# A change to a kernel

A Trainium2 kernel in raw Bass. Each change is traced through the code before it is run; then its result is given, and at the end why.

## The inputs

From the reference program:

~~~python
D_MODEL = 1024
BATCH = 1
SEQ = 256
DEPTH = 1
N_HEADS = 16
N_KV_GROUPS = 4
HEADS_PER_GROUP = N_HEADS // N_KV_GROUPS
D_QK = 96
D_V = 64
CMP_BLOCK = 32
CMP_STRIDE = 16
CMP_HIDDEN = 256
SLC_BLOCK = 64
SLC_TOPN = 16
SLC_QUERY_BLOCK = 64
WINDOW = 512
WIN_QUERY_BLOCK = 128
ATTN_SCALE = D_QK ** -0.5
FORCE_BONUS = 1e6
N_BUCKETS = 32
MAX_DISTANCE = 128
CONV_CHANNELS = D_MODEL
CONV_WIDTH = 31
PEER_HEADS = 8
PEER_NKEYS = 128
PEER_EXPERTS = PEER_NKEYS * PEER_NKEYS
PEER_DQ = 256
PEER_TOPK = 16
PEER_TOKEN_BLOCK = 128
Q_COLS = N_HEADS * D_QK
K_COLS = N_KV_GROUPS * D_QK
V_COLS = N_KV_GROUPS * D_V
NSA_GATE_COLS = 3 * N_HEADS
GLU_COLS = 2 * CONV_CHANNELS
MERGE_COLS = 2 * D_MODEL
IN_SPLITS = (Q_COLS, K_COLS, K_COLS, K_COLS, V_COLS, V_COLS, V_COLS, NSA_GATE_COLS, GLU_COLS, MERGE_COLS)
IN_COLS = sum(IN_SPLITS)
NORM_EPS = 1e-6
NEG_INF = -1e30
kernel_name = 'hybrid_nsa_conformer_peer_block'
~~~

The reference program's inputs, by name, type and shape:

~~~text
x: float32 [1, 256, 1024]
c: float32 [1, 1024]
w_ada: float32 [1, 1024, 6144]
b_ada: float32 [1, 6144]
g_pre_mix: float32 [1, 1024]
g_post_mix: float32 [1, 1024]
g_pre_ffn: float32 [1, 1024]
g_post_ffn: float32 [1, 1024]
rel_table: float32 [32, 16]
w_in: float32 [1, 1024, 7600]
cmp_w1k: float32 [1, 3072, 256]
cmp_w2k: float32 [1, 256, 96]
cmp_pos_k: float32 [1, 32, 96]
cmp_w1v: float32 [1, 2048, 256]
cmp_w2v: float32 [1, 256, 64]
cmp_pos_v: float32 [1, 32, 64]
w_attn_out: float32 [1, 1024, 1024]
conv_w: float32 [1, 31, 1, 1024]
conv_b: float32 [1, 1024]
conv_ln_g: float32 [1, 1024]
conv_ln_b: float32 [1, 1024]
w_conv_out: float32 [1, 1024, 1024]
w_out: float32 [1, 1024, 1024]
peer_wq: float32 [1, 1024, 2048]
peer_subkeys: float32 [1, 8, 2, 128, 128]
peer_u: float32 [1, 16384, 1024]
peer_v: float32 [1, 16384, 1024]
~~~

## The kernel

This version passes the check below. Parts that the changes do not touch are left out, as marked.

~~~python
from contextlib import ExitStack
import numpy as np
import concourse.bass as bass
from concourse import mybir
F32 = mybir.dt.float32
I32 = mybir.dt.int32
U32 = mybir.dt.uint32
ALU = mybir.AluOpType
ACT = mybir.ActivationFunctionType
AX = mybir.AxisListType.X
P = 128
D = 1024
DT = D // P
SEQ = 256
TT = SEQ // P
HEADS = 16
GROUPS = 4
REP = HEADS // GROUPS
DQK = 96
DV = 64
CMP_L = 32
CMP_ST = 16
NCMP = SEQ // CMP_ST - 1
NBLK = SEQ // CMP_ST
NFAR = (P - CMP_L) // CMP_ST + 1
NCG = GROUPS * NBLK - 1
HID = 256
SCALE = DQK ** -0.5
BUCKETS = 32
MAXDIST = 128
TAPS = 31
PADT = TAPS - 1
PH = 8
NK = 128
TOPK = 16
NE = PH * TOPK
REV = 2 * SEQ - 1
COPIES = 16
EPS = 1e-6
NEG = -1e30
RING = 8
ROUND = 8
CH = 4
CPT = NE // CH
HU = 1
SEG = HU * TOPK // CH
UNITS = TT * CPT // SEG
T_GLU, T_MERGE, T_QUAD, T_VC, T_V, T_CO, T_AO, T_OUT, T_WQ, TILES = 0, 16, 32, 53, 55, 63, 71, 79, 87, 103
BLK = P - DQK
EVACS = [1] * T_QUAD + [2] * (T_VC - T_QUAD) + [4] * (T_V - T_VC)
T_REV, T_W1 = 28, T_V
M_FIRST = 8
SOON, SLOTS, LATE = 9, 16, 56
DEEP = 4
C_BADA, C_GPM, C_GOM, C_GPF, C_GOF, C_CB, C_LG, C_LB, C_CW = 0, 48, 56, 64, 72, 80, 88, 96, 104
NCOLS = C_CW + TAPS * DT
VHALF = (2 * GROUPS * DV + 3 * HEADS) // 2
def row_places():
    order, place, before, seen = list(range(SOON)), [], [], {}
    for n in range(TT * NE):
        if n == LATE:
            order = list(range(SOON, SLOTS)) + order
        s = order.pop(0)
        order.append(s)
        place.append(s)
        before.append(seen.get(s, (0, -1)))
        seen[s] = (before[n][0] + 1, n)
    return place, before
PLACE, BEFORE = row_places()
def landed(n):
    return 16 * (BEFORE[n][0] + 1)
class Chain:
    def __init__(self, eng, sem):
        self.eng, self.sem, self.n, self.k = eng, sem, 0, 0
    def add(self, ins):
        ins.then_inc(self.sem, 1)
        self.k += 1
        return self.n + self.k
    def link(self, ins):
        self.eng.wait_ge(self.sem, self.add(ins))
    def enter(self, i, per):
        self.base, self.per = self.n + self.k, per
        self.n, self.k = self.base + i * per, 0
    def leave(self, times):
        assert self.k == self.per, self.k
        self.n, self.k = self.base + self.per * times, 0
def build(nc, a, out):
    ctx = ExitStack()
    with ctx:
        def sb(name, shape, dt=F32):
            return ctx.enter_context(nc.sbuf_tensor(name, shape, dt))
        def sem(name):
            return ctx.enter_context(nc.semaphore(name))
# ... lines 94 to 107 left out
        V = sb("V", [P, TT, 2 * GROUPS * DV])
        gates = sb("gates", [P, TT, 3, HEADS])
        upad = upad_.rearrange("p (j t) -> p j t", j=DT)
# ... lines 111 to 122 left out
        rows = [qf[:, v * D:(v + 1) * D] for v in range(3)] + [V[:, :, :].rearrange("p a b -> p (a b)")]
# ... lines 124 to 132 left out
        S_ = pair[:, 0:D]
        S = yf.rearrange("p (u b t) -> p u b t", u=4, b=2)
        revsb = pair[0:HEADS, 0:512]
        wide = S_.rearrange("p (j t) -> p j t", j=DT)
        junk = sc[:, 0:1024]
        tmp = pair[:, D:2 * D]
        PT = arena[:, 8:12, :].rearrange("p a b -> p (a b)").rearrange("p (u k t) -> p u k t", u=2, t=512)
        scaled = [tmp, sc[:, 1024:2048]]
# ... lines 141 to 148 left out
        cols = sb("cols", [P, NCOLS])
        mod = sb("mod", [P, 48])
# ... lines 151 to 153 left out
        shift = sb("shift", [P, DT])
        A1 = sb("A1", [P, DT])
        vec4 = sb("vec4", [P, 4, DT])
        table = sb("table", [BUCKETS + 1, HEADS])
        posk = sb("posk", [P, CMP_L])
        posv = sb("posv", [P, CMP_ST])
        w2k = sb("w2k", [P, 2, DQK])
# ... lines 161 to 171 left out
        Z = sb("Z", [P, 2, 2])
        rz = sb("rz", [P, 2, 2])
        coef = sb("coef", [P, 2, 2])
        ident = sb("ident", [P, P])
        ones = sb("ones", [P, P])
# ... lines 177 to 183 left out
        EU = SEG * CH
# ... lines 185 to 199 left out
        pb = ctx.enter_context(nc.psum_tensor("pb", [P, 8, 512], F32))
# ... lines 201 to 207 left out
        ring_used, ada_used = sem("ring_used"), sem("ada_used")
# ... lines 209 to 211 left out
        a_evac, a_v, a_gk, a_hk, a_kc, a_gv, a_hv, a_vc, a_stdc, a_z = (
            sem(n) for n in ("a_evac", "a_v", "a_gk", "a_hk", "a_kc", "a_gv", "a_hv", "a_vc", "a_stdc", "a_z"))
        p_tk, p_tv, w1v_in = sem("p_tk"), sem("p_tv"), sem("w1v_in")
        a_cexp, a_exp, a_pt, a_pct, a_row, a_h2T, a_q, a_wexp = (
            sem(n) for n in ("a_cexp", "a_exp", "a_pt", "a_pct", "a_row", "a_h2T", "a_q", "a_wexp"))
        a_s = sem("a_s")
        a_turn, a_gl, a_dg = sem("a_turn"), sem("a_gl"), sem("a_dg")
        p_rev, p_xT, p_mean, p_var, p_hk, p_kc, p_hv, p_vc = (
            sem(n) for n in ("p_rev", "p_xT", "p_mean", "p_var", "p_hk", "p_kc",
                             "p_hv", "p_vc"))
        p_cs, p_s, p_t, p_ct, p_o, p_row, p_h2T, p_sc = (
            sem(n) for n in ("p_cs", "p_s", "p_t", "p_ct", "p_o", "p_row", "p_h2T",
                             "p_sc"))
        v_chain, v_xs, v_hT, v_y, v_pos, v_sq, v_yn, v_zb = (
            sem(n) for n in ("v_chain", "v_xs", "v_hT", "v_y", "v_pos", "v_sq", "v_yn", "v_zb"))
        v_cs, v_csub, v_st, v_mx, v_m, v_row, v_x2, v_h2 = (
            sem(n) for n in ("v_cs", "v_csub", "v_st", "v_mx", "v_m", "v_row", "v_x2",
                             "v_h2"))
        v_idx, v_wsub, v_cf, v_out = sem("v_idx"), sem("v_wsub"), sem("v_cf"), sem("v_out")
        row_in = [sem(f"row_in{i}") for i in range(SLOTS)]
        v_dot, p_row_used = sem("v_dot"), sem("p_row_used")
        o_done = sem("o_done")
        rev_dram = nc.dram_tensor("rev_scratch", (HEADS, COPIES, REV), F32).ap()
        def group_of(gi):
            return divmod(gi, GROUPS)
        def evacuated(n):
            return sum(EVACS[:n + 1])
        def unit_keys(n):
            tt, g = group_of(n // REP)
            return tt, g * REP + n % REP, g, n % REP, P * (tt + 1)
        NU = TT * HEADS
        block = ctx.enter_context(nc.Block())
        @block.sync
        def _(sp):
            sp.dma_start(x[:, :, :], a["x"].rearrange("(t p) d -> p t d", p=P)).then_inc(s_x, 16)
            sp.dma_start(cact, a["c"].partition_broadcast(P)).then_inc(s_c, 16)
            sp.dma_start(cols[:, :], a["cols"]).then_inc(s_cols, 16)
            for k in range(DT):
                sp.dma_start(first_ada[2 * k], a["w_ada"][k]).then_inc(ada_in[k], 16)
# ... lines 251 to 258 left out
            def load(n):
                sp.wait_ge(ring_used, n - RING + 1)
                sp.dma_start(ring[:, n % RING, :], a["w_stream"][n]).then_inc(ring_in[n % RING], 16)
# ... lines 262 to 279 left out
        def _(g):
            g_ch = Chain(g, g_chain)
            g_ch.link(nc.gpsimd.memset(table[BUCKETS:BUCKETS + 1, :], NEG))
            nc.gpsimd.memset(eps[:, :], EPS).then_inc(g_const, 1)
            nc.gpsimd.memset(ones[:, :], 1.0 / D).then_inc(g_const, 1)
            g_ch.link(nc.gpsimd.memset(ident[:, :], 0.0))
            nc.gpsimd.affine_select(out=ident[:, :], in_=ident[:, :], compare_op=ALU.not_equal, fill=1.0, base=0,
                                    pattern=[[-1, P]], channel_multiplier=1).then_inc(g_const, 1)
            nc.gpsimd.iota(iota16[:, :], pattern=[[1, TOPK]], base=0, channel_multiplier=0,
                           allow_small_or_imprecise_dtypes=True).then_inc(g_const, 1)
            nc.gpsimd.memset(tbc[:, 0, :, NFAR:NCMP], NEG).then_inc(g_rowok, 1)
            g_ch.link(nc.gpsimd.memset(rowok[:, :], 1.0))
# ... lines 292 to 294 left out
                for k in range(8):
                    g.wait_ge(ada_used, i * 8 + k - 7)
                    g.dma_start(adaw[:, k, :], a["w_ada"][i * 8 + k]).then_inc(ada_more[k], 16)
            g.wait_ge(p_hk, 1)
            g.dma_start(w1[:, 0:CMP_ST, :], a["w1v"]).then_inc(w1v_in, 16)
            g.wait_ge(rev_out, 16)
            g.wait_ge(p_hv, 1)
            for i in range(P // COPIES):
                g.dma_start(tb[i * COPIES:(i + 1) * COPIES],
                            bass.AP(rev_dram.tensor, P - 1 - i * COPIES,
                                    [[REV - 1, COPIES], [COPIES * REV, HEADS], [1, SEQ]])).then_inc(tb_in, 16)
            g.wait_ge(p_s, NU)
            g.dma_start(subk, a["subkeys"]).then_inc(sub_in, 16)
            g.wait_ge(v_st, NU)
            g.wait_ge(v_m, DT)
            for n in range(TT * NE):
                c, e = divmod(n, CH)
                if n % (SEG * CH) == 0:
                    g.wait_ge(v_idx, n // (SEG * CH) + 1)
                if n == LATE:
                    g.wait_ge(ring_used, TILES)
                    g.wait_ge(p_sc, 2 * PH)
                if BEFORE[n][0]:
                    g.wait_ge(p_row_used, BEFORE[n][1] + 1)
# ... lines 319 to 323 left out
        def _(pe):
# ... lines 325 to 333 left out
            def column_tile(bank, tile, src, ready=None):
                w = ring[:, tile % RING, :]
                pe.wait_ge(ring_in[tile % RING], 16 * (tile // RING + 1))
                for k in range(DT):
                    if ready is not None:
                        pe.wait_ge(ready, k + 1)
                    last = mm(pb[:, bank, 0:SEQ], w[:, k * P:(k + 1) * P], src[:, k, :],
                              start=(k == 0), stop=(k == DT - 1))
                last.then_inc(ring_used, 1)
            def projection(first, last):
                for n in range(first, last):
                    pe.wait_ge(a_evac, evacuated(n - (8 if n < 12 else 4)))
                    column_tile(n % 4, n, hT)
# ... lines 347 to 356 left out
            pe.wait_ge(s_oh, 16)
            mm(pb[0:HEADS, 4, :], table[:, :], ohr, start=True, stop=True).then_inc(p_rev, 1)
            projection(13, T_V)
            def token_tile(k, tile, src, banks, width):
                w = ring[:, tile % RING, :]
                pe.wait_ge(ring_in[tile % RING], 16 * (tile // RING + 1))
                for t in range(TT):
                    for hf in range(2):
                        last = mm(pb[:, banks[t] + hf, 0:width], src[:, k, t * P:(t + 1) * P],
                                  w[:, hf * width:(hf + 1) * width], start=(k == 0), stop=(k == DT - 1))
                last.then_inc(ring_used, 1)
            pe.wait_ge(a_evac, evacuated(T_V - 1))
            for k in range(DT):
                token_tile(k, T_V + k, hT, (0, 2), VHALF)
            pe.wait_ge(v_y, 2)
            for k in range(DT):
                last = mm(pb[:, 4, 0:SEQ], ones[:, :], y[:, k, :], start=(k == 0), stop=(k == DT - 1))
            last.then_inc(p_mean, 1)
            pe.wait_ge(w1_in, 128)
            pe.wait_ge(v_pos, 4)
            for l in range(CMP_L):
# ... lines 378 to 380 left out
                if l == CMP_ST - 1:
                    last.then_inc(p_hk, 1)
            last.then_inc(p_hk, 1)
            pe.wait_ge(v_sq, 1)
            for k in range(DT):
                last = mm(pb[:, 4, SEQ:2 * SEQ], ones[:, :], upad[:, k, 0:SEQ], start=(k == 0), stop=(k == DT - 1))
            last.then_inc(p_var, 1)
            def hidden_transposed(u, bank):
                for hh in range(2):
                    last = nc.tensor.transpose(pb[:, bank, hh * 64:hh * 64 + NCG], htok[:, u, hh * P:(hh + 1) * P],
                                               ident[0:NCG, 0:NCG])
                return last
# ... lines 393 to 421 left out
            def cmp_scores(gi):
                tt, g = group_of(gi)
                if gi >= 1:
                    pe.wait_ge(v_cs, gi)
                for hh in range(REP):
                    last = mm(pb[:, 4, hh * NCMP:(hh + 1) * NCMP], qT[0:DQK, g * REP + hh, tt * P:(tt + 1) * P],
                              kcT[:, g * NBLK:g * NBLK + NCMP], start=True, stop=True)
                last.then_inc(p_cs, 1)
            def cmp_transposes(gi):
                pe.wait_ge(v_pc, gi + 1)
                if gi >= 1:
                    pe.wait_ge(a_pct, gi)
                for hh in range(REP):
                    last = nc.tensor.transpose(pb[0:NCMP, 5, hh * P:(hh + 1) * P], Sc[:, hh, :], ident[:, :])
                last.then_inc(p_ct, 1)
            def scores(n):
                tt, h, g, hh, keys = unit_keys(n)
                if n >= 2:
                    pe.wait_ge(v_st, n - 1)
                mm(pb[:, n % 2, 0:2 * keys], qT[0:DQK, h, tt * P:(tt + 1) * P], kT[0:DQK, g, 1:3, 0:keys],
                   start=True, stop=True).then_inc(p_s, 1)
            def transposes(n):
                tt, h, g, hh, keys = unit_keys(n)
                pe.wait_ge(v_p, 2 * (n + 1))
                if n >= 2:
                    pe.wait_ge(a_pt, n - 1)
                for b in range(2):
                    for kb in range(tt + 1):
                        o = (b * (tt + 1) + kb) * P
                        last = nc.tensor.transpose(pb[:, 2 + n % 2, o:o + P], S[:, n % 4, b, kb * P:(kb + 1) * P],
                                                   ident[:, :])
                last.then_inc(p_t, 1)
            def values(gi):
# ... lines 455 to 461 left out
                for b in range(2):
                    for kb in range(tt + 1):
                        last = mm(o, V[:, kb, (b * GROUPS + g) * DV:(b * GROUPS + g + 1) * DV],
                                  PT[:, gi % 2, b * (tt + 1) + kb, :], start=False, stop=(b == 1 and kb == tt))
                last.then_inc(p_o, 1)
            for n in range(NU + 3):
                if n < NU:
# ... lines 469 to 475 left out
                if n >= REP + 2 and (n - 3) % REP == REP - 1:
                    values((n - 3) // REP)
            pe.wait_ge(a_pt, NU)
            pe.wait_ge(a_pct, GROUPS * TT)
            wide_bank = (0, 1, 6, 7)
            pe.wait_ge(a_o, 2 * GROUPS * TT)
            for j in range(DT):
                if j >= 4:
                    pe.wait_ge(v_m, j - 3)
                column_tile(wide_bank[j % 4], T_AO + j, hT)
            def row(v):
                pe.wait_ge(v_row, v + 1)
                if v >= 2:
                    pe.wait_ge(a_row, v - 1)
                for j in range(DT):
                    last = mm(pb[:, 2 + 2 * (v % 2) + j // 4, (j % 4) * P:(j % 4 + 1) * P], wide[:, j, :], ident[:, :],
                              start=True, stop=True)
                last.then_inc(p_row, 1)
            for v in range(2):
                row(v)
            for k in range(DT):
                token_tile(k, T_OUT + k, y, (0, 6), 512)
            for v in range(2, 4):
                row(v)
            pe.wait_ge(v_h2, TT)
            pe.wait_ge(a_row, 4)
            for j in range(DT):
                for t in range(TT):
                    o = (j % 2) * SEQ + t * P
                    last = nc.tensor.transpose(pb[:, 2 + j // 2, o:o + P], h2[:, t, j * P:(j + 1) * P], ident[:, :])
                if j % 2:
                    last.then_inc(p_h2T, 1)
            def expert_chunk(c):
                t, i = divmod(c, CPT)
                for e in range(CH):
                    n = c * CH + e
                    pe.wait_ge(row_in[PLACE[n]], landed(n))
                    pe.wait_ge(a_dg, n + 1)
                    for hf in range(2):
                        last = mm(pb[:, 4 + 2 * t + hf, :], diag[:, c % DEEP, e, :],
                                  rowat[PLACE[n]][:, D + hf * 512:D + (hf + 1) * 512],
                                  start=(i == 0 and e == 0), stop=False, skip_group_check=True)
                    last.then_inc(p_row_used, 1)
            pe.wait_ge(a_h2T, 4)
            pe.wait_ge(sub_in, 16)
            def subkey_scores(m):
                pe.wait_ge(a_q, m + 1)
                if m >= 2:
                    pe.wait_ge(a_s, m - 1)
                for t in range(TT):
                    last = mm(pb[:, 2 + m % 2, t * NK:(t + 1) * NK], query[:, m % 4, t * P:(t + 1) * P],
                              subk[:, m, :], start=True, stop=True)
                last.then_inc(p_sc, 1)
            def query_columns(m):
                if m >= 2:
                    pe.wait_ge(a_q, m - 1)
                column_tile(m % 2, T_WQ + m, h2T)
# ... lines 533 to 548 left out
        def _(act):
# ... lines 550 to 562 left out
            def evac(n, dst, func):
                act.wait_ge(ring_used, max(n + 1, ROUND))
                fn(dst, pb[:, n if n < ROUND else n % 4, 0:SEQ], func).then_inc(a_evac, 1)
            for n in range(T_MERGE):
# ... lines 567 to 571 left out
                if n == 13:
                    act.wait_ge(p_rev, 1)
                    fn(revsb, pb[0:HEADS, 4, :], ACT.Copy).then_inc(a_rev, 1)
            for n in range(T_MERGE, T_QUAD):
                evac(n, sig[:, n - T_MERGE, :], ACT.Sigmoid)
            def head_columns(quad, i):
                if quad < GROUPS:
                    return qT[:, quad * REP + i, :]
                return kT[:, i, quad - GROUPS, :]
            for n in range(T_QUAD, T_VC):
                quad, i = divmod(n - T_QUAD, 3)
                act.wait_ge(ring_used, n + 1)
                fn(head_columns(quad, i)[0:DQK, :], pb[0:DQK, n % 4, 0:SEQ], ACT.Copy).then_inc(a_evac, 1)
                fn(head_columns(quad, 3)[i * BLK:(i + 1) * BLK, :], pb[DQK:P, n % 4, 0:SEQ], ACT.Copy).then_inc(a_evac, 1)
            for n in range(T_VC, T_V):
                act.wait_ge(ring_used, n + 1)
                for hf in range(2):
                    for to in range(2):
                        fn(vcT[to * DV:(to + 1) * DV, 2 * (n - T_VC) + hf, :], pb[hf * DV:(hf + 1) * DV, n % 4, 0:SEQ],
                           ACT.Copy).then_inc(a_evac, 1)
            act.wait_ge(ring_used, T_CO)
            for t in range(TT):
                fn(V[:, t, 0:VHALF], pb[:, 2 * t, 0:VHALF], ACT.Copy).then_inc(a_v, 1)
                fn(V[:, t, VHALF:512], pb[:, 2 * t + 1, 0:512 - VHALF], ACT.Copy).then_inc(a_v, 1)
            for t in range(TT):
                fn(gates[:, t, :, :], pb[:, 2 * t + 1, 512 - VHALF:VHALF], ACT.Sigmoid).then_inc(a_v, 1)
            act.wait_ge(p_hk, 2)
            fn(htok[:, 0, :], pb[0:NCG, 5, 0:HID], ACT.Gelu_apprx_tanh).then_inc(a_gk, 1)
            act.wait_ge(p_var, 1)
            fn(stdc[:, :], pb[:, 4, SEQ:2 * SEQ], ACT.Sqrt, bias=eps[:, :]).then_inc(a_stdc, 1)
            act.wait_ge(p_tk, 1)
            fn(hidk[:, :, 0:NCG], pb[:, 6, 0:P].rearrange("p (a b) -> p a b", a=2)[:, :, 0:NCG],
               ACT.Copy).then_inc(a_hk, 1)
            act.wait_ge(v_yn, 1)
            for j in range(DT):
                fn(y[:, j, :], y[:, j, :], ACT.Silu, scale=cols[:, C_LG + j:C_LG + j + 1],
                   bias=cols[:, C_LB + j:C_LB + j + 1]).then_inc(a_z, 1)
            act.wait_ge(p_kc, 1)
            fn(kcT[:, :], pb[0:DQK, 6, 256:256 + NCG], ACT.Copy).then_inc(a_kc, 1)
            act.wait_ge(p_hv, 1)
            fn(htok[:, 1, :], pb[0:NCG, 7, 0:HID], ACT.Gelu_apprx_tanh).then_inc(a_gv, 1)
# ... lines 613 to 617 left out
            def exps(n):
                tt, h, g, hh, keys = unit_keys(n)
                act.wait_ge(v_mx, n + 1)
                for b in range(2):
                    fn(S[:, n % 4, b, 0:keys], S[:, n % 4, b, 0:keys], ACT.Exp, bias=nm[:, n % 2, b:b + 1],
                       accum_out=Z[:, n % 2, b:b + 1]).then_inc(a_exp, 1)
            def probabilities_out(n):
                tt, h, g, hh, keys = unit_keys(n)
                gi = n // REP
                act.wait_ge(p_t, n + 1)
                if gi >= 2 and hh == 0:
                    act.wait_ge(p_o, gi - 1)
                fn(PT[:, gi % 2, 0:2 * (tt + 1), hh * P:(hh + 1) * P],
                   pb[:, 2 + n % 2, 0:2 * P * (tt + 1)].rearrange("p (k t) -> p k t", t=P), ACT.Copy).then_inc(a_pt, 1)
            def attention_out(gi):
                tt, g = group_of(gi)
                act.wait_ge(p_o, gi + 1)
                o = pb[0:DV, 6 + gi % 2, :].rearrange("p (a b t) -> p a b t", b=2, t=P)
                for odd in range(2):
                    fn(hT[odd * DV:(odd + 1) * DV, 2 * g:2 * g + 2, tt * P:(tt + 1) * P], o[:, :, odd, :],
                       ACT.Copy).then_inc(a_o, 1)
            for n in range(NU + 4):
                gi = n // REP
                if n < NU:
                    exps(n)
                    if n % REP == 0:
                        act.wait_ge(v_csub, gi + 1)
                        fn(Sc[:, :, :], Sc[:, :, :], ACT.Exp).then_inc(a_cexp, 1)
                if 2 <= n < NU + 2:
                    probabilities_out(n - 2)
                if n < NU and n % REP == 3:
                    act.wait_ge(p_ct, gi + 1)
                    if gi >= 2:
                        act.wait_ge(p_o, gi - 1)
                    fn(PcT[0:NCMP, gi % 2, :], pb[0:NCMP, 5, :], ACT.Copy).then_inc(a_pct, 1)
                if n >= REP + 3 and (n - 4) % REP == REP - 1:
                    attention_out((n - 4) // REP)
            def row(v):
                act.wait_ge(p_row, v + 1)
                fn(rows[v], pb[:, 2 + 2 * (v % 2):4 + 2 * (v % 2), :].rearrange("p a b -> p (a b)"),
                   ACT.Copy).then_inc(a_row, 1)
            for v in range(2):
                row(v)
            act.wait_ge(ring_used, T_WQ)
            act.wait_ge(p_row, 2)
            for t in range(TT):
                if t:
                    act.wait_ge(v_sc, 1)
                fn(junk, pb[:, 6 * t:6 * t + 2, :].rearrange("p a b -> p (a b)"), ACT.Square,
                   accum_out=ss[:, 2 + t:3 + t]).then_inc(a_ss, 1)
                act.wait_ge(a_ss, TT + t + 1)
            fn(std[:, 2:4], ss[:, 2:4], ACT.Sqrt, scale=1.0 / D, bias=eps[:, :]).then_inc(a_std, 1)
            for v in range(2, 4):
                row(v)
            for t in range(TT):
                act.wait_ge(v_x2, t + 1)
                fn(junk, x[:, t, :], ACT.Square, accum_out=ss[:, 4 + t:5 + t]).then_inc(a_ss, 1)
                act.wait_ge(a_ss, 2 * TT + t + 1)
            fn(std[:, 4:6], ss[:, 4:6], ACT.Sqrt, scale=1.0 / D, bias=eps[:, :]).then_inc(a_std, 1)
            for b in range(4):
                act.wait_ge(p_h2T, b + 1)
                fn(h2T[:, 2 * b:2 * b + 2, :], pb[:, 2 + b, :].rearrange("p (a t) -> p a t", a=2),
                   ACT.Copy).then_inc(a_h2T, 1)
            def unit_exp(k):
                act.wait_ge(v_wsub, k + 1)
                fn(wgt[:, SEG * k:SEG * (k + 1), :], wgt[:, SEG * k:SEG * (k + 1), :], ACT.Exp).then_inc(a_wexp, 1)
            def coefficients(c):
                b = c % DEEP
                act.wait_ge(v_dot, (c + 1) * CH)
                fn(gl[:, b, :], dot[:, b, :], ACT.Gelu_apprx_tanh).then_inc(a_gl, 1)
                act.wait_ge(v_cf, c + 1)
                if c >= DEEP:
                    act.wait_ge(p_row_used, (c - DEEP + 1) * CH)
                for s in range(CH):
                    fn(diag[:, b, s, :], ident[:, :], ACT.Copy, scale=cf[:, b, s:s + 1]).then_inc(a_dg, 1)
            def score_out(m):
                act.wait_ge(p_sc, m + 1)
                fn(ssb[:, :, m, :], pb[:, 2 + m % 2, 0:TT * NK].rearrange("p (t k) -> p t k", t=TT),
                   ACT.Copy).then_inc(a_s, 1)
            def query_out(m):
                act.wait_ge(ring_used, T_WQ + m + 1)
                fn(query[:, m % 4, :], pb[:, m % 2, 0:SEQ], ACT.Copy).then_inc(a_q, 1)
# ... lines 700 to 709 left out
            def finish_tile(t):
                act.wait_ge(p_row_used, NE * (t + 1))
                fn(junk, pb[:, 4 + 2 * t:6 + 2 * t, :].rearrange("p a b -> p (a b)"), ACT.Square,
                   accum_out=ss[:, 6 + t:7 + t]).then_inc(a_ss, 1)
                act.wait_ge(a_ss, 3 * TT + t + 1)
                fn(std[:, 6 + t:7 + t], ss[:, 6 + t:7 + t], ACT.Sqrt, scale=1.0 / D, bias=eps[:, :]).then_inc(a_std, 1)
# ... lines 716 to 728 left out
        def _(dve):
            V_ = nc.vector
            ch = Chain(dve, v_chain)
            def ada_part(i, landed, n, w=adaw):
                for s in range(8):
                    dve.wait_ge(landed[s], n * 16 + 16)
                    V_.tensor_tensor_reduce(out=w[:, s, :], in0=w[:, s, :], in1=cact, scale=1.0, scalar=0.0,
                                            op0=ALU.mult, op1=ALU.add, accum_out=modst[:, s:s + 1]
                                            ).then_inc(ada_used, 1)
                dve.wait_ge(ada_used, i * 8 + 8)
                ch.link(V_.tensor_tensor(mod[:, bass.ds(i * 8, 8)], modst[:, :], cols[:, bass.ds(i * 8 + C_BADA, 8)], ALU.add))
# ... lines 740 to 763 left out
            with dve.Fori(0, 2) as r:
# ... lines 765 to 771 left out
                for k in range(TAPS):
                    for jj in range(4):
# ... lines 774 to 778 left out
                        else:
                            dve.wait_ge(v_chain, n - 3 + (jj if k == TAPS - 1 else 0))
                            ins = V_.scalar_tensor_tensor(out=y[:, j, :], in0=upad[:, j, k:k + SEQ], scalar=w,
                                                          in1=y[:, j, :], op0=ALU.mult, op1=ALU.add)
                        if k < TAPS - 1:
                            n = ch.add(ins)
                        elif jj == 3:
                            ins.then_inc(v_y, 1)
                dve.wait_ge(v_y, r + 1)
                ada_part(r + 3, ada_more, r + 1)
            ch.leave(2)
            ada_part(5, ada_more, 3)
            ch.add(V_.tensor_tensor(vec4[:, 0, :], mod[:, 16:24], cols[:, C_GOM:C_GOM + DT], ALU.mult))
            ch.add(V_.scalar_tensor_tensor(out=vec4[:, 1, :], in0=mod[:, 32:40], scalar=1.0,
                                           in1=cols[:, C_GPF:C_GPF + DT], op0=ALU.add, op1=ALU.mult))
            ch.add(V_.tensor_copy(vec4[:, 2, :], mod[:, 24:32]))
            ch.link(V_.tensor_tensor(vec4[:, 3, :], mod[:, 40:48], cols[:, C_GOF:C_GOF + DT], ALU.mult))
            dve.wait_ge(a_evac, evacuated(T_V - 1))
            dve.wait_ge(s_small, 64)
            dve.wait_ge(v_hT, DT)
            def blocks(v):
                return v.rearrange("p (c l) -> p c l", l=CMP_ST)
            for dst, half in ((kcA, 0), (kcB, 1)):
                V_.tensor_tensor(dst[0:DQK, :].rearrange("p (g c l) -> p g c l", g=GROUPS, l=CMP_ST),
                                 kT[0:DQK, :, 0, :].rearrange("p g (c l) -> p g c l", l=CMP_ST),
                                 posk[0:DQK, half * CMP_ST:(half + 1) * CMP_ST].unsqueeze(1).unsqueeze(1).broadcast_to(
                                     (DQK, GROUPS, NBLK, CMP_ST)), ALU.add).then_inc(v_pos, 1)
            n = GROUPS * NBLK
            V_.tensor_tensor(blocks(vcAB[0:DV, :]), blocks(vcf[0:DV, :]),
                             posv[0:DV, :].unsqueeze(1).broadcast_to((DV, n, CMP_ST)), ALU.add).then_inc(v_pos, 1)
            V_.tensor_tensor(blocks(vcAB[DV:P, 0:(n - 1) * CMP_ST]), blocks(vcf[DV:P, CMP_ST:]),
                             posv[DV:P, :].unsqueeze(1).broadcast_to((DV, n - 1, CMP_ST)), ALU.add).then_inc(v_pos, 1)
            dve.wait_ge(p_mean, 1)
            ch.link(V_.tensor_tensor(y[:, :, :], y[:, :, :],
                                     pb[:, 4, 0:SEQ].unsqueeze(1).broadcast_to((P, DT, SEQ)), ALU.subtract))
            V_.tensor_tensor(upad[:, :, 0:SEQ], y[:, :, :], y[:, :, :], ALU.mult).then_inc(v_sq, 1)
            dve.wait_ge(a_stdc, 1)
            ch.link(V_.reciprocal(stdc[:, :], stdc[:, :]))
            dve.wait_ge(v_sq, 1)
            V_.tensor_tensor(y[:, :, :], y[:, :, :], stdc[:, :].unsqueeze(1).broadcast_to((P, DT, SEQ)),
                             ALU.mult).then_inc(v_yn, 1)
            dve.wait_ge(a_v, 6)
            dve.wait_ge(g_rowok, 2)
            ch.add(V_.tensor_scalar(gates[:, 0, 0, :], gates[:, 0, 0, :], rowok[:, :], None, ALU.mult))
            for j in range(DT):
                dve.wait_ge(ring_used, T_CO + j + 1)
                V_.tensor_tensor(upad[:, j, 0:SEQ], pb[:, j % 4, 0:SEQ], sig[:, DT + j, :], ALU.mult).then_inc(v_zb, 1)
            dve.wait_ge(tb_in, 16 * (P // COPIES))
            dve.wait_ge(g_rowok, 2)
# ... lines 828 to 831 left out
            def cmp_logits(gi):
                tt, g = group_of(gi)
                dve.wait_ge(p_cs, gi + 1)
                if gi >= 1:
                    dve.wait_ge(p_ct, gi)
                V_.scalar_tensor_tensor(out=Sc[:, :, :],
                                        in0=pb[:, 4, 0:REP * NCMP].rearrange("p (h n) -> p h n", h=REP),
# ... lines 839 to 844 left out
            def logits(n):
                tt, h, g, hh, keys = unit_keys(n)
                dve.wait_ge(p_s, n + 1)
                if n >= 4:
                    dve.wait_ge(p_t, n - 3)
                V_.scalar_tensor_tensor(out=S[:, n % 4, :, 0:keys],
                                        in0=pb[:, n % 2, 0:2 * keys].rearrange("p (b t) -> p b t", b=2),
                                        scalar=SCALE,
                                        in1=tb[:, h, SEQ - keys:SEQ].unsqueeze(1).broadcast_to((P, 2, keys)),
                                        op0=ALU.mult, op1=ALU.add).then_inc(v_st, 1)
            def maxima(n):
                keys = unit_keys(n)[4]
                dve.wait_ge(v_st, n + 1)
                V_.tensor_reduce(nm[:, n % 2, :], S[:, n % 4, :, 0:keys], AX, ALU.max, negate=True).then_inc(v_mx, 1)
            def shares(n):
                tt, h, g, hh, keys = unit_keys(n)
                dve.wait_ge(a_exp, 2 * (n + 1))
                ch.link(V_.reciprocal(rz[:, n % 2, :], Z[:, n % 2, :]))
                return ch.add(V_.tensor_tensor(coef[:, n % 2, :], rz[:, n % 2, :], gates[:, tt, 1:3, h], ALU.mult))
            def gated(n, ready):
                keys = unit_keys(n)[4]
                dve.wait_ge(v_chain, ready)
                for b in range(2):
                    V_.tensor_scalar(S[:, n % 4, b, 0:keys], S[:, n % 4, b, 0:keys], coef[:, n % 2, b:b + 1], None,
                                     ALU.mult).then_inc(v_p, 1)
            def cmp_gated(gi):
                tt, g = group_of(gi)
                dve.wait_ge(a_cexp, gi + 1)
                ch.link(V_.tensor_reduce(Zc[:, :], Sc[:, :, :], AX, ALU.add))
                ch.link(V_.reciprocal(rzc[:, :], Zc[:, :]))
                ch.link(V_.tensor_tensor(coefc[:, :], rzc[:, :], gates[:, tt, 0, g * REP:(g + 1) * REP], ALU.mult))
                V_.tensor_tensor(Sc[:, :, :], Sc[:, :, :], coefc[:, :].unsqueeze(2).broadcast_to((P, REP, NCMP)),
                                 ALU.mult).then_inc(v_pc, 1)
# ... lines 878 to 889 left out
                if n < NU and n % REP == 1:
                    cmp_gated(gi)
            wide_bank = (0, 1, 6, 7)
            def row(v):
                if v:
                    dve.wait_ge(p_row, v)
                else:
                    dve.wait_ge(p_t, NU)
                V_.tensor_copy(wide, vec4[:, v, :].unsqueeze(2).broadcast_to((P, DT, P))).then_inc(v_row, 1)
            row(0)
            dve.wait_ge(p_o, GROUPS * TT)
            for j in range(DT):
                dve.wait_ge(ring_used, T_AO + j + 1)
                ch.link(V_.tensor_tensor(tmp[:, 0:SEQ], pb[:, wide_bank[j % 4], 0:SEQ], sig[:, j, :], ALU.mult))
                V_.tensor_tensor(y[:, j, :], tmp[:, 0:SEQ], upad[:, j, 0:SEQ], ALU.add).then_inc(v_m, 1)
                dve.wait_ge(v_m, j + 1)
            row(1)
            for v in range(2, 4):
                row(v)
            dve.wait_ge(ring_used, T_WQ)
            dve.wait_ge(a_row, 1)
            for t in (1, 0):
                if t == 0:
                    dve.wait_ge(a_ss, TT + 1)
                V_.tensor_tensor(scaled[t], pb[:, 6 * t:6 * t + 2, :].rearrange("p a b -> p (a b)"), rows[0],
                                 ALU.mult).then_inc(v_sc, 1)
            dve.wait_ge(v_sc, 2)
            dve.wait_ge(a_std, 2)
            ch.link(V_.reciprocal(rstd[:, 2:4], std[:, 2:4]))
            for t in range(TT):
                V_.scalar_tensor_tensor(out=x[:, t, :], in0=scaled[t], scalar=rstd[:, 2 + t:3 + t], in1=x[:, t, :],
                                        op0=ALU.mult, op1=ALU.add).then_inc(v_x2, 1)
            dve.wait_ge(a_row, 4)
            for t in range(TT):
                dve.wait_ge(v_x2, t + 1)
                V_.tensor_tensor(scaled[t], x[:, t, :], rows[1], ALU.mult).then_inc(v_sc, 1)
            dve.wait_ge(v_sc, 2 + TT)
            dve.wait_ge(a_std, 3)
            ch.link(V_.reciprocal(rstd[:, 4:6], std[:, 4:6]))
            for t in range(TT):
                V_.scalar_tensor_tensor(out=h2[:, t, :], in0=scaled[t], scalar=rstd[:, 4 + t:5 + t], in1=rows[2],
                                        op0=ALU.mult, op1=ALU.add).then_inc(v_h2, 1)
            dve.wait_ge(v_h2, TT)
            def top16(n_rows, src, work, vals, idxs):
                for m in range(n_rows):
# ... lines 935 to 977 left out
            def weights(k):
                return wgt[:, SEG * k:SEG * (k + 1), :].rearrange("p a b -> p (a b)").rearrange(
                    "p (h k) -> p h k", h=HU)
            def softmax_sum(k):
                w = weights(k)
                dve.wait_ge(a_wexp, k + 1)
                ch.link(V_.tensor_reduce(wsum[:, :], w, AX, ALU.add))
                ch.link(V_.reciprocal(wsum[:, :], wsum[:, :]))
                ch.link(V_.tensor_tensor(w, w, wsum[:, :].unsqueeze(2).broadcast_to((P, HU, TOPK)), ALU.mult))
            dve.wait_ge(g_const, 4)
            def finish_tile(t):
                dve.wait_ge(a_ss, 3 * TT + t + 1)
                ch.link(V_.tensor_tensor(scaled[1], pb[:, 4 + 2 * t:6 + 2 * t, :].rearrange("p a b -> p (a b)"),
                                         rows[3], ALU.mult))
                dve.wait_ge(a_std, 4 + t)
                ch.link(V_.reciprocal(rstd[:, 6 + t:7 + t], std[:, 6 + t:7 + t]))
                V_.scalar_tensor_tensor(out=x[:, t, :], in0=scaled[1], scalar=rstd[:, 6 + t:7 + t], in1=x[:, t, :],
                                        op0=ALU.mult, op1=ALU.add).then_inc(v_out, 1)
                dve.wait_ge(v_out, t + 1)
# ... lines 997 to 1017 left out
def bucket(dist):
    exact = BUCKETS // 2
    nf = np.maximum(dist, 1).astype(np.float32)
    big = exact + (np.log(nf / np.float32(exact)) / np.float32(np.log(MAXDIST / exact)) * np.float32(BUCKETS - exact)).astype(np.int32)
    b = np.where(dist < exact, dist, np.minimum(big, BUCKETS - 1))
    return np.where(dist < 0, BUCKETS, b)
def onehot(dist):
    return (bucket(dist)[None] == np.arange(BUCKETS + 1).reshape((-1,) + (1,) * dist.ndim)).astype(np.float32)
def column_tiles(w, width):
    n = w.shape[1] // width
    t = np.zeros((n, P, DT, P), w.dtype)
    t[:, :, :, 0:width] = w.reshape(DT, P, n, width).transpose(2, 1, 0, 3)
    return t.reshape(n, P, D)
def rows128(v):
    return np.concatenate([v, np.zeros((P - v.shape[0],) + v.shape[1:], v.dtype)], axis=0)
def kernel(**inputs):
# ... lines 1034 to 1054 left out
    def col(v):
        return v.reshape(-1, P).T
    cols = np.concatenate([col(f[n][0]) for n in ("b_ada", "g_pre_mix", "g_post_mix", "g_pre_ffn", "g_post_ffn",
                                                  "conv_b", "conv_ln_g", "conv_ln_b")]
                          + [f["conv_w"][0, :, 0, :].reshape(TAPS, DT, P).transpose(2, 1, 0).reshape(P, -1)], axis=1)
# ... lines 1060 to 1078 left out
    for name, v in arrays.items():
        v = np.ascontiguousarray(v)
        feed[f"in_{name}"] = v
        aps[name] = nc.dram_tensor(f"in_{name}", v.shape, mybir.dt.from_np(v.dtype), kind="ExternalInput").ap()
    o = nc.dram_tensor("out_y", (SEQ, D), F32, kind="ExternalOutput").ap()
# ... lines 1084 to 1087 left out
~~~

## The check

Each version is built for the chip and then run in the instruction-level simulator with its race detector on. The run must end, and the outputs must be finite and agree with the reference within bounds. A version can fail by a data race, a semaphore race, a deadlock, NaN or inf, wrong values, a read of memory that it has not written, or a refusal by the build. The simulator fills memory that was never written with NaN and refuses most reads of bytes that still belong to an earlier tile.

## Change 1, to the kernel above

~~~diff
--- before.py
+++ after.py
@@ -133,7 +133,6 @@
         S_ = pair[:, 0:D]
         S = yf.rearrange("p (u b t) -> p u b t", u=4, b=2)
         revsb = pair[0:HEADS, 0:512]
-        wide = S_.rearrange("p (j t) -> p j t", j=DT)
         junk = sc[:, 0:1024]
         tmp = pair[:, D:2 * D]
         PT = arena[:, 8:12, :].rearrange("p a b -> p (a b)").rearrange("p (u k t) -> p u k t", u=2, t=512)
@@ -154,6 +153,7 @@
         shift = sb("shift", [P, DT])
         A1 = sb("A1", [P, DT])
         vec4 = sb("vec4", [P, 4, DT])
+        vrow = sb("vrow", [4 * DT, P])
         table = sb("table", [BUCKETS + 1, HEADS])
         posk = sb("posk", [P, CMP_L])
         posv = sb("posv", [P, CMP_ST])
@@ -212,26 +212,29 @@
         a_evac, a_v, a_gk, a_hk, a_kc, a_gv, a_hv, a_vc, a_stdc, a_z = (
             sem(n) for n in ("a_evac", "a_v", "a_gk", "a_hk", "a_kc", "a_gv", "a_hv", "a_vc", "a_stdc", "a_z"))
         p_tk, p_tv, w1v_in = sem("p_tk"), sem("p_tv"), sem("w1v_in")
-        a_cexp, a_exp, a_pt, a_pct, a_row, a_h2T, a_q, a_wexp = (
-            sem(n) for n in ("a_cexp", "a_exp", "a_pt", "a_pct", "a_row", "a_h2T", "a_q", "a_wexp"))
+        a_cexp, a_exp, a_pt, a_pct, a_h2T, a_q, a_wexp = (
+            sem(n) for n in ("a_cexp", "a_exp", "a_pt", "a_pct", "a_h2T", "a_q", "a_wexp"))
         a_s = sem("a_s")
         a_turn, a_gl, a_dg = sem("a_turn"), sem("a_gl"), sem("a_dg")
         p_rev, p_xT, p_mean, p_var, p_hk, p_kc, p_hv, p_vc = (
             sem(n) for n in ("p_rev", "p_xT", "p_mean", "p_var", "p_hk", "p_kc",
                              "p_hv", "p_vc"))
-        p_cs, p_s, p_t, p_ct, p_o, p_row, p_h2T, p_sc = (
-            sem(n) for n in ("p_cs", "p_s", "p_t", "p_ct", "p_o", "p_row", "p_h2T",
+        p_cs, p_s, p_t, p_ct, p_o, p_h2T, p_sc = (
+            sem(n) for n in ("p_cs", "p_s", "p_t", "p_ct", "p_o", "p_h2T",
                              "p_sc"))
         v_chain, v_xs, v_hT, v_y, v_pos, v_sq, v_yn, v_zb = (
             sem(n) for n in ("v_chain", "v_xs", "v_hT", "v_y", "v_pos", "v_sq", "v_yn", "v_zb"))
-        v_cs, v_csub, v_st, v_mx, v_m, v_row, v_x2, v_h2 = (
-            sem(n) for n in ("v_cs", "v_csub", "v_st", "v_mx", "v_m", "v_row", "v_x2",
+        v_cs, v_csub, v_st, v_mx, v_m, v_x2, v_h2 = (
+            sem(n) for n in ("v_cs", "v_csub", "v_st", "v_mx", "v_m", "v_x2",
                              "v_h2"))
         v_idx, v_wsub, v_cf, v_out = sem("v_idx"), sem("v_wsub"), sem("v_cf"), sem("v_out")
         row_in = [sem(f"row_in{i}") for i in range(SLOTS)]
         v_dot, p_row_used = sem("v_dot"), sem("p_row_used")
         o_done = sem("o_done")
+        v_vec, p_vec, a_vec, rows_out, rows_in = (sem(n) for n in ("v_vec", "p_vec", "a_vec", "rows_out", "rows_in"))
+        v_ys = sem("v_ys")
         rev_dram = nc.dram_tensor("rev_scratch", (HEADS, COPIES, REV), F32).ap()
+        rows_dram = nc.dram_tensor("rows_scratch", (4 * DT, P), F32).ap()
         def group_of(gi):
             return divmod(gi, GROUPS)
         def evacuated(n):
@@ -295,6 +298,8 @@
                 for k in range(8):
                     g.wait_ge(ada_used, i * 8 + k - 7)
                     g.dma_start(adaw[:, k, :], a["w_ada"][i * 8 + k]).then_inc(ada_more[k], 16)
+            g.wait_ge(a_vec, 1)
+            g.dma_start(rows_dram, vrow[:, :]).then_inc(rows_out, 16)
             g.wait_ge(p_hk, 1)
             g.dma_start(w1[:, 0:CMP_ST, :], a["w1v"]).then_inc(w1v_in, 16)
             g.wait_ge(rev_out, 16)
@@ -305,6 +310,12 @@
                                     [[REV - 1, COPIES], [COPIES * REV, HEADS], [1, SEQ]])).then_inc(tb_in, 16)
             g.wait_ge(p_s, NU)
             g.dma_start(subk, a["subkeys"]).then_inc(sub_in, 16)
+            g.wait_ge(rows_out, 16)
+            for v in range(4):
+                if v == 3:
+                    g.wait_ge(p_o, GROUPS * TT)
+                g.dma_start(rows[v], rows_dram[v * DT:(v + 1) * DT].rearrange("j p -> (j p)").partition_broadcast(P)
+                            ).then_inc(rows_in, 16)
             g.wait_ge(v_st, NU)
             g.wait_ge(v_m, DT)
             for n in range(TT * NE):
@@ -365,13 +376,16 @@
                         last = mm(pb[:, banks[t] + hf, 0:width], src[:, k, t * P:(t + 1) * P],
                                   w[:, hf * width:(hf + 1) * width], start=(k == 0), stop=(k == DT - 1))
                 last.then_inc(ring_used, 1)
+            pe.wait_ge(v_vec, 4)
+            nc.tensor.transpose(pb[0:4 * DT, 7, 256:256 + P], vec4[:, :, :].rearrange("p v j -> p (v j)"),
+                                ident[:, :]).then_inc(p_vec, 1)
+            pe.wait_ge(v_ys, 1)
+            mm(pb[:, 4, 0:SEQ], ones[:, :], tmp[:, 0:SEQ], start=True, stop=True).then_inc(p_mean, 1)
             pe.wait_ge(a_evac, evacuated(T_V - 1))
             for k in range(DT):
                 token_tile(k, T_V + k, hT, (0, 2), VHALF)
-            pe.wait_ge(v_y, 2)
-            for k in range(DT):
-                last = mm(pb[:, 4, 0:SEQ], ones[:, :], y[:, k, :], start=(k == 0), stop=(k == DT - 1))
-            last.then_inc(p_mean, 1)
+            pe.wait_ge(v_sq, 1)
+            mm(pb[:, 4, SEQ:2 * SEQ], ones[:, :], tmp[:, SEQ:2 * SEQ], start=True, stop=True).then_inc(p_var, 1)
             pe.wait_ge(w1_in, 128)
             pe.wait_ge(v_pos, 4)
             for l in range(CMP_L):
@@ -381,10 +395,6 @@
                 if l == CMP_ST - 1:
                     last.then_inc(p_hk, 1)
             last.then_inc(p_hk, 1)
-            pe.wait_ge(v_sq, 1)
-            for k in range(DT):
-                last = mm(pb[:, 4, SEQ:2 * SEQ], ones[:, :], upad[:, k, 0:SEQ], start=(k == 0), stop=(k == DT - 1))
-            last.then_inc(p_var, 1)
             def hidden_transposed(u, bank):
                 for hh in range(2):
                     last = nc.tensor.transpose(pb[:, bank, hh * 64:hh * 64 + NCG], htok[:, u, hh * P:(hh + 1) * P],
@@ -483,22 +493,10 @@
                 if j >= 4:
                     pe.wait_ge(v_m, j - 3)
                 column_tile(wide_bank[j % 4], T_AO + j, hT)
-            def row(v):
-                pe.wait_ge(v_row, v + 1)
-                if v >= 2:
-                    pe.wait_ge(a_row, v - 1)
-                for j in range(DT):
-                    last = mm(pb[:, 2 + 2 * (v % 2) + j // 4, (j % 4) * P:(j % 4 + 1) * P], wide[:, j, :], ident[:, :],
-                              start=True, stop=True)
-                last.then_inc(p_row, 1)
-            for v in range(2):
-                row(v)
             for k in range(DT):
-                token_tile(k, T_OUT + k, y, (0, 6), 512)
-            for v in range(2, 4):
-                row(v)
+                pe.wait_ge(v_m, k + 1)
+                token_tile(k, T_OUT + k, y, (2, 4), 512)
             pe.wait_ge(v_h2, TT)
-            pe.wait_ge(a_row, 4)
             for j in range(DT):
                 for t in range(TT):
                     o = (j % 2) * SEQ + t * P
@@ -589,6 +587,8 @@
                     for to in range(2):
                         fn(vcT[to * DV:(to + 1) * DV, 2 * (n - T_VC) + hf, :], pb[hf * DV:(hf + 1) * DV, n % 4, 0:SEQ],
                            ACT.Copy).then_inc(a_evac, 1)
+            act.wait_ge(p_vec, 1)
+            fn(vrow[:, :], pb[0:4 * DT, 7, 256:256 + P], ACT.Copy).then_inc(a_vec, 1)
             act.wait_ge(ring_used, T_CO)
             for t in range(TT):
                 fn(V[:, t, 0:VHALF], pb[:, 2 * t, 0:VHALF], ACT.Copy).then_inc(a_v, 1)
@@ -652,23 +652,14 @@
                     fn(PcT[0:NCMP, gi % 2, :], pb[0:NCMP, 5, :], ACT.Copy).then_inc(a_pct, 1)
                 if n >= REP + 3 and (n - 4) % REP == REP - 1:
                     attention_out((n - 4) // REP)
-            def row(v):
-                act.wait_ge(p_row, v + 1)
-                fn(rows[v], pb[:, 2 + 2 * (v % 2):4 + 2 * (v % 2), :].rearrange("p a b -> p (a b)"),
-                   ACT.Copy).then_inc(a_row, 1)
-            for v in range(2):
-                row(v)
             act.wait_ge(ring_used, T_WQ)
-            act.wait_ge(p_row, 2)
             for t in range(TT):
                 if t:
                     act.wait_ge(v_sc, 1)
-                fn(junk, pb[:, 6 * t:6 * t + 2, :].rearrange("p a b -> p (a b)"), ACT.Square,
+                fn(junk, pb[:, 2 + 2 * t:4 + 2 * t, :].rearrange("p a b -> p (a b)"), ACT.Square,
                    accum_out=ss[:, 2 + t:3 + t]).then_inc(a_ss, 1)
                 act.wait_ge(a_ss, TT + t + 1)
             fn(std[:, 2:4], ss[:, 2:4], ACT.Sqrt, scale=1.0 / D, bias=eps[:, :]).then_inc(a_std, 1)
-            for v in range(2, 4):
-                row(v)
             for t in range(TT):
                 act.wait_ge(v_x2, t + 1)
                 fn(junk, x[:, t, :], ACT.Square, accum_out=ss[:, 4 + t:5 + t]).then_inc(a_ss, 1)
@@ -788,11 +779,18 @@
                 ada_part(r + 3, ada_more, r + 1)
             ch.leave(2)
             ada_part(5, ada_more, 3)
-            ch.add(V_.tensor_tensor(vec4[:, 0, :], mod[:, 16:24], cols[:, C_GOM:C_GOM + DT], ALU.mult))
-            ch.add(V_.scalar_tensor_tensor(out=vec4[:, 1, :], in0=mod[:, 32:40], scalar=1.0,
-                                           in1=cols[:, C_GPF:C_GPF + DT], op0=ALU.add, op1=ALU.mult))
-            ch.add(V_.tensor_copy(vec4[:, 2, :], mod[:, 24:32]))
-            ch.link(V_.tensor_tensor(vec4[:, 3, :], mod[:, 40:48], cols[:, C_GOF:C_GOF + DT], ALU.mult))
+            V_.tensor_tensor(vec4[:, 0, :], mod[:, 16:24], cols[:, C_GOM:C_GOM + DT], ALU.mult).then_inc(v_vec, 1)
+            V_.scalar_tensor_tensor(out=vec4[:, 1, :], in0=mod[:, 32:40], scalar=1.0,
+                                    in1=cols[:, C_GPF:C_GPF + DT], op0=ALU.add, op1=ALU.mult).then_inc(v_vec, 1)
+            V_.tensor_copy(vec4[:, 2, :], mod[:, 24:32]).then_inc(v_vec, 1)
+            V_.tensor_tensor(vec4[:, 3, :], mod[:, 40:48], cols[:, C_GOF:C_GOF + DT], ALU.mult).then_inc(v_vec, 1)
+            V_.tensor_reduce(tmp[:, 0:SEQ], y[:, :, :].rearrange("p j t -> p t j"), AX, ALU.add).then_inc(v_ys, 1)
+            dve.wait_ge(p_mean, 1)
+            ch.link(V_.tensor_tensor(y[:, :, :], y[:, :, :],
+                                     pb[:, 4, 0:SEQ].unsqueeze(1).broadcast_to((P, DT, SEQ)), ALU.subtract))
+            ch.link(V_.tensor_tensor(upad[:, :, 0:SEQ], y[:, :, :], y[:, :, :], ALU.mult))
+            V_.tensor_reduce(tmp[:, SEQ:2 * SEQ], upad[:, :, 0:SEQ].rearrange("p j t -> p t j"), AX, ALU.add
+                             ).then_inc(v_sq, 1)
             dve.wait_ge(a_evac, evacuated(T_V - 1))
             dve.wait_ge(s_small, 64)
             dve.wait_ge(v_hT, DT)
@@ -808,13 +806,8 @@
                              posv[0:DV, :].unsqueeze(1).broadcast_to((DV, n, CMP_ST)), ALU.add).then_inc(v_pos, 1)
             V_.tensor_tensor(blocks(vcAB[DV:P, 0:(n - 1) * CMP_ST]), blocks(vcf[DV:P, CMP_ST:]),
                              posv[DV:P, :].unsqueeze(1).broadcast_to((DV, n - 1, CMP_ST)), ALU.add).then_inc(v_pos, 1)
-            dve.wait_ge(p_mean, 1)
-            ch.link(V_.tensor_tensor(y[:, :, :], y[:, :, :],
-                                     pb[:, 4, 0:SEQ].unsqueeze(1).broadcast_to((P, DT, SEQ)), ALU.subtract))
-            V_.tensor_tensor(upad[:, :, 0:SEQ], y[:, :, :], y[:, :, :], ALU.mult).then_inc(v_sq, 1)
             dve.wait_ge(a_stdc, 1)
             ch.link(V_.reciprocal(stdc[:, :], stdc[:, :]))
-            dve.wait_ge(v_sq, 1)
             V_.tensor_tensor(y[:, :, :], y[:, :, :], stdc[:, :].unsqueeze(1).broadcast_to((P, DT, SEQ)),
                              ALU.mult).then_inc(v_yn, 1)
             dve.wait_ge(a_v, 6)
@@ -890,28 +883,18 @@
                 if n < NU and n % REP == 1:
                     cmp_gated(gi)
             wide_bank = (0, 1, 6, 7)
-            def row(v):
-                if v:
-                    dve.wait_ge(p_row, v)
-                else:
-                    dve.wait_ge(p_t, NU)
-                V_.tensor_copy(wide, vec4[:, v, :].unsqueeze(2).broadcast_to((P, DT, P))).then_inc(v_row, 1)
-            row(0)
             dve.wait_ge(p_o, GROUPS * TT)
             for j in range(DT):
                 dve.wait_ge(ring_used, T_AO + j + 1)
                 ch.link(V_.tensor_tensor(tmp[:, 0:SEQ], pb[:, wide_bank[j % 4], 0:SEQ], sig[:, j, :], ALU.mult))
                 V_.tensor_tensor(y[:, j, :], tmp[:, 0:SEQ], upad[:, j, 0:SEQ], ALU.add).then_inc(v_m, 1)
                 dve.wait_ge(v_m, j + 1)
-            row(1)
-            for v in range(2, 4):
-                row(v)
             dve.wait_ge(ring_used, T_WQ)
-            dve.wait_ge(a_row, 1)
+            dve.wait_ge(rows_in, 64)
             for t in (1, 0):
                 if t == 0:
                     dve.wait_ge(a_ss, TT + 1)
-                V_.tensor_tensor(scaled[t], pb[:, 6 * t:6 * t + 2, :].rearrange("p a b -> p (a b)"), rows[0],
+                V_.tensor_tensor(scaled[t], pb[:, 2 + 2 * t:4 + 2 * t, :].rearrange("p a b -> p (a b)"), rows[0],
                                  ALU.mult).then_inc(v_sc, 1)
             dve.wait_ge(v_sc, 2)
             dve.wait_ge(a_std, 2)
@@ -919,7 +902,6 @@
             for t in range(TT):
                 V_.scalar_tensor_tensor(out=x[:, t, :], in0=scaled[t], scalar=rstd[:, 2 + t:3 + t], in1=x[:, t, :],
                                         op0=ALU.mult, op1=ALU.add).then_inc(v_x2, 1)
-            dve.wait_ge(a_row, 4)
             for t in range(TT):
                 dve.wait_ge(v_x2, t + 1)
                 V_.tensor_tensor(scaled[t], x[:, t, :], rows[1], ALU.mult).then_inc(v_sc, 1)
~~~

### Trace

1. The hunks, in order.
 - `wide` (a view of `S_`) goes.
 - `vrow` [32, 128] is added.
 - `a_row`, `p_row`, `v_row` go; `v_vec`, `p_vec`, `a_vec`, `rows_out`, `rows_in`, `v_ys` and DRAM `rows_dram` [32, 128] come.
 - gpsimd: one store of `vrow` before the `w1v` load, and four broadcast loads into `rows[0..3]` after `subk`.
 - PE: a transpose into bank 7, columns 256:384. The mean (bank 4, 0:256) and variance (bank 4, 256:512) become one matmul each, from `tmp`. The `row` matmuls go; the T_OUT tiles move from banks 0,1,6,7 to 2..5.
 - ACT: the copy to `vrow`; `row` goes; squares read banks 2..5.
 - DVE: `vec4` counts on `v_vec`; two reductions into `tmp`; the mean and square block moves earlier; `row` goes; `rows_in` 64 replaces `a_row`.

2. Names and shapes. `vec4` as "p (v j)" is [128, 32], so its transpose is [32, 128], matching `pb[0:4 * DT, 7, 256:256 + P]`. 512 bytes of fp32 at columns 256..383 stay in one bank. Row v*8+j holds `vec4[p, v, j]`. `rows_dram[v*8:(v+1)*8]` flattened gives index j*128+p, the feature order the old diagonal product gave. Destination `rows[3]` is V viewed as 2*512 = 1024 columns, equal to D. The layout is right.

3. Does the sum by reduction equal the old sum? `tensor_reduce` over "p t j" sums eight j per (p, t) into [128, 256]; `ones` is 1/D, so one matmul yields the mean over 1024 channels. The squares follow the same path into `tmp[:, SEQ:2 * SEQ]`. Only rounding order changes.

4. Is `y` complete at the first reduction? The last loop trip runs `dve.wait_ge(v_y, r + 1)`, r = 1, so v_y is 2. That count comes from jj = 3; jj = 0..2 precede it on a strict FIFO engine. Completed outputs are read after the wait, with `ada_part(4)`, `ada_part(5)` and their links between.

5. The four `vec4` operations read `mod`, whose last write is linked in `ada_part(5)`. They write distinct rows, and nothing on DVE reads `vec4` afterwards. PE waits `v_vec` 4. The vanished link costs nothing.

6. DVE chain: the reduction raises v_ys to 1, PE writes bank 4 and raises p_mean, and the DVE subtract follows. It is linked before the square, which is linked before the second reduction. PE waits v_sq 1 before writing bank 4 at 256:512, so the DVE bank-4 read is over and no collision arises. The removed DVE `v_sq` wait is carried by `a_stdc`: ACT needed p_var, which needed v_sq. The later `upad` writes also follow it.

7. Bank 4 before the mean: ACT's `revsb` copy sits at n = 13. The last projection trip, n = 54, waits `evacuated(50)`, an ACT count issued after that copy on a FIFO engine. Bank 4 is free even though the mean now precedes `evacuated(T_V - 1)`. The later `cmp_scores` write follows ACT's `stdc` read through `kcT`, which ACT writes later, if the unseen wait on `a_kc` stands as before.

8. Bank 7: tile 7's evacuation is covered by the same count. ACT reads the transpose after p_vec 1. Could PE write the hidden-v product there while ACT reads? That product needs the `w1v` load, and gpsimd issues it after `g.wait_ge(a_vec, 1)`. So the read precedes the load, given the PE wait on `w1v_in` in an omitted line. The printed key loop ends in bank 5, as `htok[:, 0]` shows.

9. Does the new early waiting make a cycle? PE stops at v_vec 4 and v_ys 1. DVE reaches those from the GLU outputs and `ada_more`, whose DMAs gpsimd issues before waiting a_vec. DVE then needs p_mean, which PE gives before any token tile. ACT at p_vec has finished its T_V evacuations. gpsimd waits a_vec, then p_hk, both without needing a later gpsimd DMA. No cycle among the printed waits.

10. Is `tmp` free so early? `tmp` is `pair[:, D:2 * D]`; `revsb` is columns 0:512, so the `rev_out` transfer is disjoint. The declarations of `kcA`, `kcB` and `vcAB` are left out. DVE writes those after v_sq with no wait for p_var, so an alias onto `tmp` would race with PE's variance read. The printed lines show no such alias. Otherwise `tmp` is next written in the output loop, long after p_var.

11. Row loads. `rows[0..2]` lie in `qf`, taken as the storage of `qT`. Their start follows `p_s` NU = 32. Scores read `qT`; compressed scores also do, and gi = 7 must be done before unit 31, since ACT exponentiates it at n = 28. MATMULs complete in program order, so reads are over. For v = 3 gpsimd waits p_o 8, after which V is dead. The DRAM read follows rows_out 16, a complete count. DVE waits rows_in 64, all four loads, so no intermediate value is interpreted.

12. T_OUT banks. t = 0 uses 2,3 and t = 1 uses 4,5. Banks 2,3 were last read by ACT (a_pt 32 waited) and bank 5 by ACT (a_pct 8). Bank 4's last reader is DVE `cmp_logits`, partly left out; `v_pc` 8, waited before the last `cmp_transposes`, follows it. Input `y[:, k]` is awaited by v_m k+1; k = 0 needs 1, k = 7 needs 8. The AO tiles use 0,1,6,7, so DVE's reads of those cannot meet T_OUT writes.

13. Removed DVE `p_t` NU: it protected S. The first `y` write now follows p_o 8, and `values(7)` comes after `transposes(31)` in PE order. Covered.

14. Squares and scaling. ACT t = 0 reads 2,3 while DVE t = 1 reads 4,5. DVE t = 0 waits a_ss 3; ACT t = 1 waits v_sc 1. Each bank pair has one reader at a time. ACT's dropped p_row 2 is implied by ring_used 87, which needs v_m 8. The h2 transposes into 2..5 wait v_h2 2, behind both DVE reads and a_std 2, so dropping `a_row` 4 there is harmless.

15. Later users: query tiles in 0,1 and expert sums in 6,7 come after v_m 8; expert sums in 4,5 come after a_h2T 4. Row gathers start at v_idx 1, later on DVE than rows_in 64. `finish_tile` reads `rows[3]` after it too.

16. Weighing. No printed access is unordered and no wait lacks an increment. SBUF growth is 512 bytes and semaphores rise by three; totals cannot be formed. The riskiest new access is PE's variance read of `tmp[:, SEQ:2 * SEQ]`, ordered by `pe.wait_ge(v_sq, 1)` on the write side and resting on unseen aliases for overwrites. The broadcasts over `qT` close by `g.wait_ge(p_s, NU)`. The forecast is a pass.

Verdict before the run: it passes the check (chance of passing: 80 in 100).

### Result

The version passed the check. It also gave the right result on a Trainium2 chip.

## Why change 1 passed

A near version failed with a data race:

~~~text
PsumBankConflict: PSUM bank conflict (core 0): PE WRITE(pb) and the earlier DVE READ(pb) both use PSUM bank 0, partitions 0-31, and nothing orders them: the earlier instruction is DVE instruction #667 and engine PE is only synchronized with DVE instructions through #666.
Prior Instruction I-7800 : DVE TensorTensor wait:S[ring_used]>=76 out=[dt.float32@pair_set+1024:[[2048, 128], [1, 256]]] in=[dt.float32@pb_set:[[4096, 128], [1, 256]], dt.float32@sig_set+1024:[[4096, 128], [1, 256]]] op=AluOpType.mult  update:S[v_chain]++1
[cut]
~~~

From that version to this one:

~~~diff
--- before.py
+++ after.py
@@ -495,5 +495,6 @@
                 column_tile(wide_bank[j % 4], T_AO + j, hT)
             for k in range(DT):
-                token_tile(k, T_OUT + k, y, (0, 6), 512)
+                pe.wait_ge(v_m, k + 1)
+                token_tile(k, T_OUT + k, y, (2, 4), 512)
             pe.wait_ge(v_h2, TT)
             for j in range(DT):
@@ -656,5 +657,5 @@
                 if t:
                     act.wait_ge(v_sc, 1)
-                fn(junk, pb[:, 6 * t:6 * t + 2, :].rearrange("p a b -> p (a b)"), ACT.Square,
+                fn(junk, pb[:, 2 + 2 * t:4 + 2 * t, :].rearrange("p a b -> p (a b)"), ACT.Square,
                    accum_out=ss[:, 2 + t:3 + t]).then_inc(a_ss, 1)
                 act.wait_ge(a_ss, TT + t + 1)
@@ -894,5 +895,5 @@
                 if t == 0:
                     dve.wait_ge(a_ss, TT + 1)
-                V_.tensor_tensor(scaled[t], pb[:, 6 * t:6 * t + 2, :].rearrange("p a b -> p (a b)"), rows[0],
+                V_.tensor_tensor(scaled[t], pb[:, 2 + 2 * t:4 + 2 * t, :].rearrange("p a b -> p (a b)"), rows[0],
                                  ALU.mult).then_inc(v_sc, 1)
             dve.wait_ge(v_sc, 2)
~~~

The easiest place to break was the hand-over from the attention-output tiles to the T_OUT tiles on PE. The removed PE `row(1)` waited for `v_row` 2. DVE raised that only after its `row(1)`, behind all eight `sig` multiplies and adds, so it covered both the PSUM reads and `y`. Without it, PE's last wait on DVE there is `pe.wait_ge(v_m, j - 3)` at j = 7, which is `v_m` 4.

The near version went straight on with `token_tile(k, T_OUT + k, y, (0, 6), 512)`. The message names DVE #667, waiting `ring_used` 76, which is j = 4, reading bank 0 (`wide_bank[0]`). PE was synchronized only through #666, and wrote bank 0. That PE write is the k = 0 T_OUT tile, PE's next write to bank 0 after the j = 4 tile that #667 reads. The T_OUT reads of `y[:, 4]` to `y[:, 7]` also had no wait that covered them, since `v_m` 4 covers only `y[:, 0]` to `y[:, 3]`.

This version closes both. `(2, 4)` puts the outputs in banks 2 to 5, whose attention readers are waited for by `a_pt` 32, `a_pct` 8 and the `v_pc` chain. `pe.wait_ge(v_m, k + 1)` orders each read of `y[:, k]`. The query tiles return to banks 0 and 1 after `v_m` 8. The Square and the DVE multiply follow to the same banks. The rule that two engines need an order on a bank comes from the message and the Trainium skill's page on PSUM.

The trace in hindsight. The forecast was right. Step 12 decided it: T_OUT in banks 2 to 5, with `v_m` k + 1 before each `y[:, k]`; steps 14 and 15 follow the readers and the return of the query tiles.

Step 11's reason for compressed scores, "since ACT exponentiates it at n = 28", is not an order the printed waits prove: `scores(31)` waits `v_st` 30, and the place of `cmp_scores(7)` on PE is in left-out lines. Steps 7, 8, 10 and 13 also lean on left-out lines: the `a_kc` wait, the `w1v_in` wait, the storage of `kcA` and `vcAB`, and the loop order on PE. The pass shows no race from these in the simulator; the chip run shows a right result there.

To carry over. When a removed block carried the wait that covered the last reads of reused PSUM banks and of its operand, recount the remaining waits up to the next matmul: here `v_m` 4 did not cover the read at j = 4, and either other banks or a later count was needed, plus a wait for `y`.
